# Four-layer transformer forward pass with varied mixers in split float32r

A Trainium2 kernel in Tile, and a series of changes to it. Each change is traced through the code, then its result is given.

`diff_attention`, `hgrn` and `swa` each run four head groups; `weave` interleaves the generator `attend`, which yields weights of work, with `stream.take`, whose steps compute projections for this and the next group and then output products. `Stream` fetches raw weights by DMA and splits them into high and low float32r parts, and `mm3` adds three matmuls per product in PSUM. Inside `manual_schedule` PE, ACT and DVE keep the order in which the code issues their work, and a tile must be written earlier in the code, by an earlier fill step than the `attend` step that reads it. Normalisation and transposes into `oTs` are queued in `self.later` and run in layers by `settle`. Activations live in slots of shared tags such as `a8` and `k2` that a tile receives at its first write.

## The inputs

The reference program's inputs, by name, type and shape:

~~~text
x: float32 [1, 512, 1024]
p: float32 [4, 1, 512, 256]
rel_bias: float32 [32, 16]
hg_lower_bound: float32 [4, 1024]
da_w_in: float32 [2, 1024, 3072]
da_lambda: float32 [2, 4, 64]
da_subln: float32 [2, 128]
da_w_out: float32 [2, 1024, 1024]
hg_w_in: float32 [1, 1024, 4096]
hg_gnorm: float32 [1, 128]
hg_w_out: float32 [1, 1024, 1024]
sw_w_in: float32 [1, 1024, 1280]
sw_sinks: float32 [1, 16]
sw_w_out: float32 [1, 1024, 1024]
ln_g: float32 [4, 2, 1024]
ln_b: float32 [4, 2, 1024]
w_up: float32 [4, 1024, 4096]
w_down: float32 [4, 4096, 1024]
w_ple: float32 [4, 256, 1024]
w_ple_gate: float32 [4, 1024, 1024]
positions_2: int32 [1, 512]
norm1_w_2: float32 [1, 1024]
w_in_2: float32 [1, 1024, 7168]
merge_gate_b_2: float32 [1, 2, 1024]
ret_gn_w_2: float32 [1, 1024]
w_ret_o_2: float32 [1, 1024, 1024]
lru_conv_w_2: float32 [1, 4, 1024]
lru_conv_b_2: float32 [1, 1024]
lru_w_r_2: float32 [1, 4, 256, 256]
lru_b_r_2: float32 [1, 4, 256]
lru_w_i_2: float32 [1, 4, 256, 256]
lru_b_i_2: float32 [1, 4, 256]
lru_lambda_2: float32 [1, 1024]
w_lru_o_2: float32 [1, 1024, 1024]
w_out_2: float32 [1, 1024, 1024]
norm2_w_2: float32 [1, 1024]
ffn_w_up_2: float32 [1, 1024, 6144]
ffn_conv_w_2: float32 [1, 3, 3072]
ffn_conv_b_2: float32 [1, 3072]
ffn_w_down_2: float32 [1, 3072, 1024]
norm_f_w_2: float32 [1024]
~~~

## The kernel

This version passes the check below. Parts that the changes do not touch are left out, as marked.

~~~python
import math
from contextlib import ExitStack
import numpy as np
import concourse.bass as bass
import concourse.tile as tile
from concourse import mybir
from concourse._compat import with_exitstack
F32 = mybir.dt.float32
F32R = mybir.dt.float32r
I32 = mybir.dt.int32
AF = mybir.ActivationFunctionType
ALU = mybir.AluOpType
AX = mybir.AxisListType
PSUM = bass.MemoryType.PSUM
DRAM = bass.MemoryType.DRAM
P = 128
S = 512
NT = S // P
D = 1024
NC = D // P
DEPTH = 4
ALPHA = (2 * DEPTH) ** 0.25
LN_EPS = 1e-5
RMS_EPS = 1e-6
GN_EPS = 1e-6
N_BUCKETS = 32
MAX_DISTANCE = 128
MASKED = -1e30
RET_DK = 128
RET_CHUNK = 64
DA_J = S + P - 1
SW_J = 3 * P - 1
HG_LEVELS = (1, 2, 4, 8, 16, 32, 64)
NAMES = (
    "x", "p", "rel_bias", "hg_lower_bound", "da_w_in", "da_lambda", "da_subln", "da_w_out",
    "hg_w_in", "hg_gnorm", "hg_w_out", "sw_w_in", "sw_sinks", "sw_w_out", "ln_g", "ln_b",
    "w_up", "w_down", "w_ple", "w_ple_gate", "positions_2", "norm1_w_2", "w_in_2",
# ... lines 38 to 41 left out
def shape_constants():
# ... lines 43 to 57 left out
    mask = np.zeros((P, len(HG_LEVELS), P // 2), np.int32)
    for n, lev in enumerate(HG_LEVELS):
        t = s.reshape(-1, 2, lev)[:, 1].reshape(-1)
        mask[:, n] = ((s[:, None] // lev) % 2 == 0) & (t[None] // lev == s[:, None] // lev + 1)
    lg = np.log1p(-(2.0 ** (-5.0 - np.arange(4))))
    j, i = np.arange(P)[:, None], np.arange(S)[None]
    seen = i // RET_CHUNK >= j // RET_CHUNK
    decay = np.exp(lg[None, :, None] * np.abs(i - j)[:, None]) * seen[:, None] * RET_DK ** -0.5
    half = RET_DK // 2
    freq = (10000.0 ** (-np.arange(half) / half)).astype(f32)
    rope = np.stack([np.tile(freq, 2), np.repeat([-1.0, 1.0], half)], 1)
    return {
        "c_ident": np.eye(P, dtype=f32),
        "c_hot": hot,
        "c_mask": mask,
        "c_decay": np.ascontiguousarray(decay.astype(f32)),
        "c_rope": np.ascontiguousarray(rope.astype(f32)),
    }
def run(steps):
    for _ in steps:
        pass
def weave(main, fill, rate):
    due = 0.0
    for n in main:
        due += rate * (1 if n is None else n)
        while due >= 1:
            due -= 1
            next(fill, None)
    run(fill)
class Weights:
    def __init__(self, net, src):
        self.net, self.src, self.raw, self.parts = net, src, {}, None
    def fetch(self, z):
        halves, k, n, _ = self.src
        r = self.net.raw.tile([P, 1024], F32, tag="raw", name="raw")[:, :k * n // 2]
        self.raw[z] = r = r.rearrange("p (k n) -> p k n", k=k // 2)
        for cols, src in halves[z]:
            self.net.dma(r[:, :, cols], src)
    def convert(self, z):
        net, (_, k, n, perm) = self.net, self.src
        if not self.parts:
            h = net.whi.tile([P, 2048], F32R, tag="wh", name="wh")[:, :k * n]
            l = net.wlo.tile([P, 2048], F32R, tag="wl", name="wl")[:, :k * n]
            self.parts = tuple(t.rearrange("p (k n) -> p k n", k=k) for t in (h, l))
        r, zs = self.raw.pop(z), slice(z * k // 2, (z + 1) * k // 2)
        hv, lv = (t[:, zs] for t in self.parts)
        for dst, src in perm or [(lambda t: t, lambda t: t)]:
            net.nc.scalar.copy(dst(hv), src(r))
            net.nc.vector.tensor_sub(dst(lv), src(r), dst(hv).bitcast(F32))
class Stream:
    RAW = 3
    def __init__(self, net, jobs, tail=()):
        tiles = lambda srcs: [Weights(net, src) for src in srcs]
        self.jobs = [(tiles(srcs), steps, n) for srcs, steps, n in jobs]
        self.tail = tiles(tail)
        self.halves = [(t, z) for ts in [ts for ts, _, _ in self.jobs] + [self.tail] for t in ts for z in range(2)]
        self.fetched = self.converted = self.used = 0
    def fetch(self, n):
        for t, z in self.halves[self.fetched:n]:
            t.fetch(z)
            self.fetched += 1
    def convert(self, n):
        self.fetch(self.converted + self.RAW)
        for t, z in self.halves[self.converted:n]:
            t.convert(z)
            self.converted += 1
            self.fetch(self.converted + self.RAW)
    def take(self, n=1):
        for _ in range(n):
            tiles, steps, count = self.jobs.pop(0)
            self.used += 2 * len(tiles)
            self.convert(self.used)
            ahead = len(self.jobs[0][0]) if self.jobs else len(self.tail)
            done, last = self.converted, self.used + 2 * min(ahead, 3 - len(tiles))
            for step, _ in enumerate(steps(*(t.parts for t in tiles))):
                self.convert(done + int((last - done) * (step + 0.5) / count + 0.5))
                yield
            self.convert(last)
    def rest(self):
        self.convert(len(self.halves))
        return [t.parts for t in self.tail]
def chain(*steps):
    for s in steps:
        yield from s
class Net:
    def __init__(self, ctx, tc, io):
        self.tc, self.nc, self.io = tc, tc.nc, io
        pool = lambda name, bufs, **kw: ctx.enter_context(tc.tile_pool(name=name, bufs=bufs, **kw))
# ... lines 146 to 157 left out
        self.dram = pool("dram", 1, space=DRAM)
        self.later = []
    def big(self):
        return self.a8.tile([P, 2048], F32R, tag="a8", name="a8")
    def big4(self, dt=F32R):
        t = self.big().rearrange("p (c s) -> p c s", c=4)
        return t if dt is F32R else t.bitcast(dt)
    def mid(self):
        return self.k2.tile([P, S], F32, tag="k2", name="k2")
    def work(self):
        return self.e2.tile([P, S], F32, tag="e2", name="e2")
    def small(self, n, dt=F32):
        return self.sm.tile([P, 16], dt, tag="sm", name="sm")[:, :n]
    def bankA(self):
        return self.psA.tile([P, S], F32, tag="A", name="A")
    def bankD(self):
        return self.psD.tile([P, S], F32, tag="D", name="D")
    def bankT(self):
        return self.psT.tile([P, S], F32, tag="T", name="T")
    def cst(self, shape, name, dt=F32):
        return self.const.tile(shape, dt, tag=name, name=name)
    def dma(self, out, in_):
        self.nc.sync.dma_start(out=out, in_=in_)
    def dma2(self, out, in_):
        self.nc.gpsimd.dma_start(out=out, in_=in_)
    ALL = slice(None)
    def load(self, src):
        w = Weights(self, src)
        for z in range(2):
            w.fetch(z)
            w.convert(z)
        return w.parts
    def cols(self, w, c0):
        wv = w[:, c0:c0 + 256].rearrange("(k p) n -> p k n", p=P)
        return [[(self.ALL, wv[:, 4 * z:4 * z + 4])] for z in range(2)], 8, 256, None
    def rows4(self, w, r0, n):
        wv = w[r0:r0 + 512, n * 512:n * 512 + 512].rearrange("(k p) n -> p k n", p=P)
        return [[(self.ALL, wv[:, 2 * z:2 * z + 2])] for z in range(2)], 4, 512, None
    def rows2(self, w, c0, c1):
        return [[(self.ALL, w[c * P:c * P + P].rearrange("(k p) n -> p k n", p=P))] for c in (c0, c1)], 2, 1024, None
    def load_cols(self, *args):
        return self.load(self.cols(*args))
    def load_rows4(self, *args):
        return self.load(self.rows4(*args))
    def load_rows2(self, *args):
        return self.load(self.rows2(*args))
    def mm3(self, ps, lhs, rhs, first, last):
        (lh, ll), (rh, rl) = lhs, rhs
        mm = self.nc.tensor.matmul
        mm(ps, lh, rh, start=first, stop=False)
        mm(ps, lh, rl, start=False, stop=False)
        mm(ps, ll, rh, start=False, stop=last)
    def mm3s(self, products):
        mm = self.nc.tensor.matmul
        for n in range(3):
            for ps, (lh, ll), (rh, rl) in products:
                mm(ps, ll if n == 2 else lh, rl if n == 1 else rh, start=n == 0, stop=n == 2)
    def hT(self):
        return (lambda k: self.hTh[:, k, :]), (lambda k: self.hTl[:, k, :])
    def fm_steps(self, tiles, evict, split=False, act=None):
        ah, al = act or self.hT()
        def part(ps, w, j, c):
            js = slice(j * P, j * P + P)
            for k in range(NC):
                self.mm3(ps, (w[0][:, k, js], w[1][:, k, js]), (ah(k)[:, c], al(k)[:, c]), k == 0, k == NC - 1)
                yield
# ... lines 224 to 230 left out
        for c in (slice(0, 256), slice(256, 512)):
            for u, w in tiles:
# ... lines 233 to 235 left out
                for j in range(2):
                    evict(u, j, ps[:, j], c)
    def fm(self, *args, **kw):
        run(self.fm_steps(*args, **kw))
    def tm256_steps(self, w, evict):
# ... lines 241 to 250 left out
    def split_to(self, hi, lo, src):
        self.nc.scalar.copy(hi, src)
        self.nc.vector.tensor_sub(lo, src, hi.bitcast(F32))
    def rsqrt(self, v, n, engine=None):
        V = engine or self.nc.vector
        y, h, t = self.small(n), self.small(n), self.small(n)
        def square():
            if n == 1:
                V.scalar_tensor_tensor(h, in0=y, scalar=v, in1=y, op0=ALU.mult, op1=ALU.mult)
            else:
                V.tensor_mul(h, y, y)
                V.tensor_mul(h, h, v)
# ... lines 263 to 338 left out
        def get(key, n, m=1):
            c, a = where[key]
            return c[:, a + n:a + n + m]
# ... lines 342 to 353 left out
    def biases(self):
# ... lines 355 to 366 left out
        line = self.dram.tile([16, n], F32, tag="line", name="line")
        self.dma2(line, rev)
        self.toep = self.dram.tile([16, P, S], F32, tag="toep", name="toep")
        self.toep_sw = self.dram.tile([16, P, 2 * P], F32, tag="toep_sw", name="toep_sw")
        def spread(dst, m, k, j0, width):
            l = line[:]
            self.dma(dst[m:m + k], bass.AP(tensor=l.tensor, offset=l.offset + m * n + j0 + P - 1,
                                           ap=[[n, k], [-1, P], [1, width]]))
# ... lines 375 to 406 left out
    def boundary(self, tail, half):
        for t in range(NT):
            tail(t)
            if t % 2:
                half(t // 2)
    def layer_norm(self, tail, i, n):
# ... lines 413 to 418 left out
        def half(h_):
            for q in range(2):
                h = self.hres[:, 2 * h_ + q]
                st = self.st.tile([P, 2, 6], F32, tag="st", name="st")
# ... lines 423 to 463 left out
    def rehT(self, tail=lambda t: None):
        self.boundary(tail, lambda h_: self.transposed(lambda q: self.hres[:, 2 * h_ + q], h_))
    def load_x(self, t):
        self.dma(self.hres[:, t], self.io["x"][t * P:t * P + P])
# ... lines 468 to 484 left out
    def out_tail(self, ws, acts):
        banks = {}
        def part(n, t):
            ts = slice(t * P, t * P + P)
            for z in range(2):
                if n == 0:
                    banks[t, z] = self.bankD()
                for k in range(2):
                    hi, lo = acts[n][k]
                    self.mm3(banks[t, z], (hi[:, ts], lo[:, ts]),
                             tuple(w[:, k, z * 512:z * 512 + 512] for w in ws[n]), n == 0 and k == 0, n == 1 and k == 1)
                if n == 1:
                    self.add_res(banks[t, z], t, z, None)
        def tail(t):
            for n, u in {0: ((0, 0), (0, 1), (1, 0)), 1: ((1, 1),)}.get(t, ((0, t), (1, t))):
                part(n, u)
        return tail
    def down_part(self, ps, w, act, kk, t, first, done):
        ts = slice(t * P, t * P + P)
        for k in range(4):
            hi, lo = act(kk * 4 + k)
            self.mm3(ps, (hi[:, ts], lo[:, ts]), (w[0][:, k, :], w[1][:, k, :]), first and k == 0, done and k == 3)
# ... lines 507 to 515 left out
    def down_tail(self, w, r0, act):
        for n in range(2):
            w_ = self.load_rows4(w, r0, n)
            for t in range(NT):
                ps = self.bankD()
                self.down_part(ps, w_, act, 0, t, True, True)
                self.add_res(ps, t, n, None)
        ws = [self.load_rows4(w, r0 + 512, n) for n in range(2)]
        def tail(t):
            for n in range(2):
                ps = self.bankD()
                self.down_part(ps, ws[n], act, 1, t, True, True)
                self.add_res(ps, t, n, None)
        return tail
    def ffn(self, i):
        nc, io = self.nc, self.io
        acts = {}
        def up(g):
            hi, lo = {}, {}
            def evict(u, j, ps, s):
# ... lines 536 to 541 left out
                self.split_to(hi[c // 4][:, c % 4, s], lo[c // 4][:, c % 4, s], a)
            todo = [(u, lambda u=u: self.load_cols(io["w_up"][i], g * D + u * 256)) for u in range(4)]
            if g == 0:
                self.fm([(u, w()) for u, w in todo[:3]], evict, split=True)
                self.affine()
                todo = todo[3:]
            for u, w in todo:
                self.fm([(u, w())], evict)
            acts[g] = lambda c: (hi[c // 4][:, c % 4], lo[c // 4][:, c % 4])
        up(0)
        for g in range(4):
            if g < 3:
                up(g + 1)
                self.down(io["w_down"][i], g * D, acts[g], ALPHA if g == 0 else None)
        return self.down_tail(io["w_down"][i], 3 * D, acts[3])
    def ple_in(self, i):
# ... lines 558 to 560 left out
        for tp in range(2):
            m = self.mid().rearrange("p (t d) -> p t d", t=2)
            self.dma(m, pr[:, 2 * tp:2 * tp + 2])
            pin.append(m)
        pT = self.big4()
        for c in range(2):
# ... lines 567 to 595 left out
            for t in range(NT):
                self.down_part(acc[t], w_, hT, kk, t, kk == 0, kk == 1)
        self.affine()
        for t in range(NT):
            add(acc[t], t, 0)
        ws = [self.load_rows4(w, kk * 512, 1) for kk in range(2)]
        def tail(t):
            ps = self.bankD()
            for kk in range(2):
                self.down_part(ps, ws[kk], hT, kk, t, kk == 0, kk == 1)
            add(ps, t, 1)
        return tail
    def qk_evict(self, dst, j, ps, scale, s=slice(0, S)):
        nc = self.nc
        hi, lo = dst[:, j, s], dst[:, 2 + j, s]
        if scale is None:
            self.split_to(hi, lo, ps)
        else:
            nc.scalar.activation(hi, ps, AF.Copy, scale=scale)
            nc.vector.scalar_tensor_tensor(lo, in0=ps, scalar=scale, in1=hi.bitcast(F32), op0=ALU.mult, op1=ALU.subtract)
    ORDERED = {mybir.EngineType.PE, mybir.EngineType.Activation, mybir.EngineType.DVE}
    def groups_then_out(self, attend, jobs, counts, rates, out):
        oTs = []
        pair = lambda oT: [(oT[:, c], oT[:, 2 + c]) for c in range(2)]
        def to_res(ns):
            return ([out(n) for n in ns],
                    lambda *ws: self.out_steps(ws, [pair(oTs[n]) for n in ns], None if ns[0] else ALPHA), 16 * len(ns))
        jobs = [to_res(j) if isinstance(j[0], int) else j for j in jobs]
        stream = Stream(self, jobs, [out(2), out(3)])
        stream.convert(2)
        yield
        for p in range(4):
            oTs.append(self.big4())
            with self.tc.manual_schedule(engines=self.ORDERED):
                weave(attend(p, oTs[p]), stream.take(counts[p]), rates[p])
        while self.later:
            self.settle()
        yield self.out_tail(stream.rest(), [pair(oTs[n]) for n in (2, 3)])
    def unit_rms(self, po, z=None):
        nc = self.nc
        sq, ss = self.work().rearrange("p (t d) -> p t d", t=NT), self.small(4)
        nc.scalar.activation(sq, po, AF.Square)
        nc.vector.tensor_reduce(out=ss, in_=sq, axis=AX.X, op=ALU.add)
        V = nc.gpsimd
        if z is None:
            V.tensor_scalar(ss, in0=ss, scalar1=1.0, scalar2=P * RMS_EPS, op0=ALU.mult, op1=ALU.add)
        else:
            zz = self.small(4)
            V.tensor_mul(zz, z, z)
            V.tensor_scalar(zz, in0=zz, scalar1=P * RMS_EPS, scalar2=None, op0=ALU.mult)
            V.tensor_add(ss, ss, zz)
        return self.rsqrt(ss, 4, V)
    def settle(self, age=0):
        for entry in self.later:
            entry[0] += 1
        while self.later and self.later[0][0] > age:
            self.later.pop(0)[1]()
    def back(self, po, factor, use):
        nc = self.nc
        n = factor.shape[1]
        def scale():
# ... lines 657 to 659 left out
            def transposes():
                pt = self.bankT()
                for t in range(NT):
                    nc.tensor.transpose(pt[:, t * P:t * P + P], on[:, t * P:t * P + P], self.ident)
                use(pt)
            self.later.append([0, transposes])
        self.later.append([0, scale])
    def diff_attention(self, i, j, wq=None, first=None):
        nc, io = self.nc, self.io
        w_in = io["da_w_in"][j]
        acts = {}
        def ev(p):
            return lambda u, b, ps, s: self.qk_evict(acts[p][u], b, ps, (0.125, None)[u], s)
        def project_q(p, w):
            acts[p] = self.big4(), self.big4(), [self.mid().rearrange("p (t d) -> p t d", t=2) for _ in range(2)]
            yield from self.fm_steps([(0, w)], ev(p))
        def project_k(p, w):
            yield from self.fm_steps([(1, w)], ev(p))
        def project_v(p, w):
            yield from self.tm256_steps(w, lambda tp, ps: nc.scalar.copy(acts[p][2][tp], ps))
        def job(steps, p, c):
            return [self.cols(w_in, c * D + 256 * p)], (lambda w: steps(p, w)), 16
        def attend(p, oT):
            q, k, v = acts[p]
            bias = biases.pop(p)
            sums = {}
            def scores(b, t):
# ... lines 687 to 697 left out
                for m, ps in enumerate(pss):
# ... lines 699 to 702 left out
                    nc.scalar.activation(em, em, AF.Exp, scale=-1.0, bias=nm[:, m, t:t + 1],
                                         accum_out=z[:, m, t:t + 1])
                    e.append(em)
                c = cf[:, t:t + 1]
                nc.vector.reciprocal(c, z[:, 1, t:t + 1])
# ... lines 708 to 727 left out
            def finish(b):
                rs = self.unit_rms(po[b].rearrange("p (t d) -> p t d", t=NT), sums[b][0][:, 0])
                self.back(po[b], rs, lambda pt: self.qk_evict(oT, b, pt, self.col("da_subln", j)))
            units = [(b, t) for b in range(2) for t in range(NT)]
            prev = None
            for n, u in enumerate(units + [None]):
                a = scores(*u) if u else None
                yield 1
                self.settle(1)
                if prev:
                    values(*prev)
                    if prev[1] == NT - 1:
                        finish(prev[0])
                if not u:
                    return
                yield 1.5 if prev else 4
                prev = *u, turn(*u, a)
                yield 0.5
                if first and p == 0 and n == 2:
                    first()
                if first and p < 3 and n == (0 if p else 2):
                    self.spread(p + 1)
                if p < 3 and n == 4:
                    fetch_bias(p + 1, self.dma2)
        jobs = []
        for p in range(4):
            jobs.append(job(project_v, p, 2))
            jobs += [job(project_q, p + 1, 0), job(project_k, p + 1, 1)] if p < 3 else [(0, 1)]
        biases = {}
        def fetch_bias(p, dma):
            biases[p] = self.big4(F32)
            dma(biases[p], self.toep[4 * p:4 * p + 4].rearrange("m p c -> p m c"))
        acts[0] = self.big4(), self.big4(), [self.mid().rearrange("p (t d) -> p t d", t=2) for _ in range(2)]
        fetch_bias(0, self.dma)
        tiles = [(0, wq or self.load_cols(w_in, 0)), (1, self.load_cols(w_in, D))]
        groups = self.groups_then_out(attend, jobs, (3, 3, 3, 2), (1.7, 1.7, 1.7, 1.5),
                                      lambda p: self.rows2(io["da_w_out"][j], 2 * p, 2 * p + 1))
        next(groups)
        self.fm(tiles, ev(0), split=True)
        return next(groups)
    def hgrn(self, i):
        nc, io = self.nc, self.io
        w_in = io["hg_w_in"][0]
        x = self.col("hg_lower_bound", 0, 32).rearrange("p (d c) -> p d c", d=DEPTH)
        mx, sm_, lb, oml = self.small(8), self.small(8), self.cst([P, 8], "lb"), self.cst([P, 8], "oml")
        nc.vector.tensor_reduce(out=mx, in_=x.rearrange("p d c -> p c d"), axis=AX.X, op=ALU.max)
        xs = self.mid()[:, :32]
        xv = xs.rearrange("p (d c) -> p d c", d=DEPTH)
        nc.vector.tensor_tensor(xv, x, mx.unsqueeze(1).to_broadcast([P, DEPTH, 8]), op=ALU.subtract)
        ex = self.mid()[:, :32]
        self.exp_small(ex, xs)
        ev = ex.rearrange("p (d c) -> p d c", d=DEPTH)
        nc.vector.tensor_reduce(out=sm_, in_=ev.rearrange("p d c -> p c d"), axis=AX.X, op=ALU.add)
        nc.vector.reciprocal(sm_, sm_)
        nc.vector.tensor_copy(lb, ev[:, 1])
        for d in range(2, i + 1):
            nc.vector.tensor_add(lb, lb, ev[:, d])
        nc.vector.tensor_mul(lb, lb, sm_)
        nc.vector.tensor_scalar(oml, in0=lb, scalar1=-0.5, scalar2=0.5, op0=ALU.mult, op1=ALU.add)
        base = self.cst([P, 8], "base")
        nc.vector.tensor_add(base, lb, oml)
        mask = self.cst([P, len(HG_LEVELS), P // 2], "mask", I32)
        self.dma(mask, io["c_mask"])
        acts, ivs = {}, {}
        def gate_q(p):
            def ev(u, b, ps, s):
                th = self.mid()[:, s]
                nc.scalar.activation(th, ps, AF.Tanh, scale=0.5)
                nc.vector.scalar_tensor_tensor(acts[p][b][:, 0, s], in0=th, scalar=1.0, in1=ps, op0=ALU.add, op1=ALU.mult)
            return ev
        def gate_f(p):
            def ev(u, b, ps, s):
                c = 2 * p + b
                f = acts[p][b][:, 2, s]
                th = self.mid()[:, s]
                nc.scalar.activation(th, ps, AF.Tanh, scale=0.5)
                nc.gpsimd.tensor_scalar(f, in0=th, scalar1=oml[:, c:c + 1], scalar2=base[:, c:c + 1],
                                        op0=ALU.mult, op1=ALU.add)
                nc.gpsimd.tensor_scalar(acts[p][b][:, 1, s], in0=f, scalar1=-0.5, scalar2=0.5, op0=ALU.mult, op1=ALU.add)
            return ev
        def project_q(p, w):
            acts[p] = [self.big4(F32) for _ in range(2)]
            yield from self.fm_steps([(0, w)], gate_q(p))
        def project_f(p, w):
            yield from self.fm_steps([(0, w)], gate_f(p))
        def project_i(p, w):
            iv = ivs[p] = [self.mid().rearrange("p (t d) -> p t d", t=2) for _ in range(2)]
            yield from self.tm256_steps(w, lambda tp, ps: nc.scalar.copy(iv[tp], ps))
        def project_g(p, w):
            def ev(u, b, ps, s):
                g = acts[p][b][:, 3, s]
                nc.scalar.activation(g, ps, AF.Tanh, scale=0.5)
                nc.vector.scalar_tensor_tensor(g, in0=g, scalar=1.0, in1=ps, op0=ALU.add, op1=ALU.mult)
            yield from self.fm_steps([(0, w)], ev)
        def job(steps, p, c):
            return [self.cols(w_in, c * D + 256 * p)], (lambda w: steps(p, w)), 16
        def attend(p, oT):
# ... lines 825 to 827 left out
            def start(b):
                Q, K, f = (heads[b][:, n] for n in range(3))
                ps = self.bankD().rearrange("p (t s) -> p t s", t=NT)
                for t in range(NT):
                    ts = slice(t * P, t * P + P)
                    nc.tensor.matmul(ps[:, t], K[:, ts], Q[:, ts], start=True, stop=True)
                nc.vector.tensor_tensor(ats[b][:, 0].rearrange("p (t s) -> p t s", t=NT), ps,
                                        self.ident.unsqueeze(1).to_broadcast([P, NT, P]), op=ALU.mult)
                nc.vector.tensor_mul(Q, Q, f)
                state[b] = (f, 0)
            def level(b, lev):
                Q, K = heads[b][:, 0], heads[b][:, 1]
# ... lines 840 to 843 left out
                if lev < P:
                    n = HG_LEVELS.index(lev)
                    for t in range(NT):
                        ts = slice(t * P, t * P + P)
                        q_odd = Q[:, ts].rearrange("p (n two l) -> p n two l", two=2, l=lev)[:, :, 1]
                        nc.tensor.matmul(ps[:, t * 64:t * 64 + 64], K[:, ts], q_odd, start=True, stop=True)
                    for t in range(NT):
                        dst = diag[:, t * P:t * P + P].rearrange("p (n two l) -> p n two l", two=2, l=lev)[:, :, 1]
                        src = ps[:, t * 64:t * 64 + 64].rearrange("p (n l) -> p n l", l=lev)
                        nc.vector.copy_predicated(dst, mask[:, n].rearrange("p (n l) -> p n l", l=lev), src)
                elif lev == P:
                    for n, t in enumerate((1, 3)):
                        nc.tensor.matmul(ps[:, n * P:n * P + P], K[:, t * P - P:t * P], Q[:, t * P:t * P + P],
                                         start=True, stop=True)
                    nc.scalar.copy(off[:, :256], ps[:, :256])
                else:
                    for s in range(2):
                        nc.tensor.matmul(ps[:, s * 256:s * 256 + 256], K[:, s * P:s * P + P], Q[:, 256:],
                                         start=True, stop=True)
                    nc.scalar.copy(off[:, 256:768], ps)
                    return
# ... lines 865 to 873 left out
            def finish(b):
# ... lines 875 to 878 left out
                for t in range(NT):
                    blocks = [(t, dv[:, t])]
                    if t % 2:
                        blocks.append((t - 1, off[:, (t // 2) * P:(t // 2) * P + P]))
                    if t >= 2:
                        blocks += [(s, off[:, 256 + s * 256 + (t - 2) * P:256 + s * 256 + (t - 1) * P]) for s in range(2)]
# ... lines 885 to 888 left out
                def use(pt):
                    full = self.work()
                    nc.vector.scalar_tensor_tensor(full, in0=pt, scalar=self.col("hg_gnorm", 0), in1=heads[b][:, 3],
                                                   op0=ALU.mult, op1=ALU.mult)
                    self.split_to(oT[:, b], oT[:, 2 + b], full)
                self.back(po, rs, use)
            yield
            for b in range(2):
                start(b)
                yield 1.5
                self.settle()
            for lev in HG_LEVELS + (P, 2 * P):
                for b in range(2):
                    level(b, lev)
                    yield
                self.settle(1)
            for b in range(2):
                finish(b)
                yield
        ig = lambda p: [job(project_i, p, 2), job(project_g, p, 3)]
        qf = lambda p: [job(project_q, p, 0), job(project_f, p, 1)]
        jobs = ig(0) + qf(1) + ig(1) + qf(2) + ig(2) + [(0,)] + qf(3) + ig(3) + [(1,)]
        acts[0] = [self.big4(F32) for _ in range(2)]
        ev = gate_q(0), gate_f(0)
        tiles = [(u, self.load_cols(w_in, u * D)) for u in range(2)]
        groups = self.groups_then_out(attend, jobs, (4, 4, 5, 3), (2.9, 2.9, 3.5, 2),
                                      lambda p: self.rows2(io["hg_w_out"][0], 2 * p, 2 * p + 1))
        next(groups)
        self.fm(tiles, lambda u, *a: ev[u](u, *a), split=True)
        return next(groups)
    def swa(self, i):
        nc, io = self.nc, self.io
        w_in = io["sw_w_in"][0]
        nsink = self.cst([P, 16], "turn")
        nc.vector.tensor_scalar(nsink, in0=self.sink, scalar1=-1.0, scalar2=None, op0=ALU.mult)
        kv = self.big4()
        kvF = kv.bitcast(F32)
        def ev_kv(b, ps, s):
            if b == 0:
                self.split_to(kv[:, 0, s], kv[:, 1, s], ps)
                return
            nc.scalar.copy(kv[:, 2, s], ps)
            pt = self.bankT()[:, s]
            for t in range((s.stop - s.start) // P):
                nc.tensor.transpose(pt[:, t * P:t * P + P], kvF[:, 2, s][:, t * P:t * P + P], self.ident)
            nc.scalar.copy(kv[:, 3, s], pt)
        def seg(u):
            src = lambda s: w_in[:, s * 512 + u * P:s * 512 + u * P + P].rearrange("(k p) n -> p k n", p=P)
            halves = [[(slice(s * P, s * P + P), src(s)[:, 4 * z:4 * z + 4]) for s in range(2)] for z in range(2)]
            dst = lambda s: lambda t: t.rearrange("p k (b s x) -> p k s b x", b=2, s=2)[:, :, s]
# ... lines 939 to 941 left out
        def ev_q(u):
            acts[u] = self.big4()
            return lambda n, b, ps, s: self.qk_evict(acts[u], b, ps, 0.125, s)
        def project(u, w):
            yield from self.fm_steps([(0, w)], ev_q(u))
        def job(u):
            return [seg(u)], (lambda w: project(u, w)), 16
        def attend(u, oT):
            q = acts[u]
            bias = [self.mid().rearrange("p (h c) -> p h c", h=2) for _ in range(2)]
            for s in range(2):
                h0 = 8 * s + 2 * u
                self.dma(bias[s], self.toep_sw[h0:h0 + 2].rearrange("m p c -> p m c"))
            z, zk = (self.small(16).rearrange("p (s t x) -> p s t x", s=2, t=NT) for _ in range(2))
            nms = [self.small(8).rearrange("p (s t) -> p s t", s=2) for _ in range(2)]
            rows = [slice(64 * s, 64 * s + 64) for s in range(2)]
            ons = [self.work() for _ in range(2)]
            def scores(x, tp):
# ... lines 960 to 968 left out
                for s in range(2):
                    head = 8 * s + 2 * u + x
                    for y in range(2):
                        t = 2 * tp + y
                        wd = 256 if t else P
                        e = es[s][:, y, :wd]
                        nc.vector.tensor_tensor_reduce(
# ... lines 976 to 982 left out
            def turn(x, tp, es):
                ats = []
                for s in range(2):
# ... lines 986 to 991 left out
                    nc.scalar.copy(aT, pt[:, :P * len(blocks)])
                    ats.append((s, aT, blocks))
                return ats
            def values(ats, po):
# ... lines 996 to 1008 left out
            for h in [(x, tp) for x in range(2) for tp in range(2)] + [None]:
                es = scores(*h) if h else None
                yield 1
                self.settle(1)
                if prev:
                    (x, tp), ats = prev
                    if tp == 0:
                        pos[x] = self.bankD().rearrange("p (t s d) -> p t s d", t=NT, s=2)
                    values(ats, pos[x])
                    if tp:
                        finish(x, pos[x])
                if h:
                    yield 1.5 if prev else 3
                    prev = h, turn(*h, es)
                    yield 0.5
            def transposes(s):
                pt = self.bankT()
                for t in range(NT):
                    nc.tensor.transpose(pt[:, t * P:t * P + P], ons[s][:, t * P:t * P + P], self.ident)
                self.split_to(oT[:, s], oT[:, 2 + s], pt)
            self.later += [[0, lambda s=s: transposes(s)] for s in range(2)]
        q0 = ev_q(0)
        tiles = [(0, self.load(seg(0))), (1, self.load_cols(w_in, D))]
        groups = self.groups_then_out(attend, [job(u) for u in range(1, 4)] + [(0, 1)], (1, 1, 1, 1), (1.1, 1.1, 1.1, 2.2),
                                      lambda u: self.rows2(io["sw_w_out"][0], u, 4 + u))
        next(groups)
        self.fm(tiles, lambda n, *a: ev_kv(*a) if n else q0(n, *a), split=True)
        return next(groups)
    def rope(self):
        nc, io = self.nc, self.io
        col = self.cst([P, 2], "ropecol")
        self.dma(col, io["c_rope"])
        R = self.cst([P, 2, S], "rope")
        pi_ = self.k2.tile([P, S], I32, tag="k2", name="k2")
        src = io["positions_2"].rearrange("a s -> (a s)")
        self.dma(pi_, bass.AP(tensor=src.tensor, offset=src.offset, ap=[[0, P], [1, S]]))
        ang, n, y = self.mid(), self.mid(), self.mid()
        nc.vector.tensor_copy(ang, pi_)
        nc.vector.tensor_scalar(ang, in0=ang, scalar1=col[:, 0:1], scalar2=None, op0=ALU.mult)
        two_pi = 2 * math.pi
        parts, rest = [], two_pi
        for bits in (7, 9, 9):
            step = 2.0 ** (math.floor(math.log2(rest)) + 1 - bits)
            parts.append(math.floor(rest / step) * step)
            rest -= parts[-1]
        parts.append(float(np.float32(rest)))
        magic = 1.5 * 2.0 ** 23
        for out, quarter in ((R[:, 0], 0.25), (R[:, 1], 0.0)):
            nc.vector.tensor_scalar(n, in0=ang, scalar1=1.0 / two_pi, scalar2=quarter, op0=ALU.mult, op1=ALU.add)
            nc.vector.tensor_scalar(n, in0=n, scalar1=magic, scalar2=-magic, op0=ALU.add, op1=ALU.add)
            nc.vector.scalar_tensor_tensor(y, in0=n, scalar=-parts[0], in1=ang, op0=ALU.mult, op1=ALU.add)
            for c in parts[1:]:
                nc.vector.scalar_tensor_tensor(y, in0=n, scalar=-c, in1=y, op0=ALU.mult, op1=ALU.add)
            nc.vector.tensor_scalar(y, in0=y, scalar1=quarter * two_pi, scalar2=math.pi, op0=ALU.add, op1=ALU.min)
            nc.vector.tensor_scalar(y, in0=y, scalar1=-math.pi, scalar2=None, op0=ALU.max)
            nc.scalar.activation(out, y, AF.Sin)
        nc.vector.tensor_scalar(R[:, 1], in0=R[:, 1], scalar1=col[:, 1:2], scalar2=None, op0=ALU.mult)
        self.R = R
    def mixer(self):
        nc, io = self.nc, self.io
        w_in = io["w_in_2"][0]
        R = self.R
        dec = self.big4(F32)
        self.dma(dec, io["c_decay"])
        og, qk, vs, sgs = {}, {}, {}, {}
        def ev_qk(pr):
            def ev(u, b, ps, s):
                dst = qk[pr][u]
                sw, m = self.mid()[:, s], self.mid()[:, s]
                nc.scalar.copy(sw[0:64], ps[64:128])
                nc.scalar.copy(sw[64:128], ps[0:64])
                nc.vector.tensor_tensor(m, ps, R[:, 0, s], op=ALU.mult)
                nc.vector.tensor_tensor(sw, sw, R[:, 1, s], op=ALU.mult)
                nc.vector.tensor_add(m, m, sw)
                self.split_to(dst[:, b, s], dst[:, 2 + b, s], m)
            return ev
        def project(pr, u):
            def steps(w):
                if u == 0:
                    qk[pr] = self.big4(), self.big4()
                yield from self.fm_steps([(u, w)], ev_qk(pr))
            return [self.cols(w_in, 512 * u + 256 * pr)], steps, 16
        def project_v(h):
            def steps(w):
                v = vs[h] = [self.mid().rearrange("p (t d) -> p t d", t=2) for _ in range(2)]
                yield from self.tm256_steps(w, lambda tp, ps: nc.scalar.copy(v[tp], ps))
            return [self.cols(w_in, D + 256 * h)], steps, 16
        def project_g(h):
            def steps(w):
                sg = sgs[h] = [self.mid() for _ in range(2)]
                def ev(u, c, ps, s):
                    nc.scalar.activation(sg[c], ps, AF.Tanh, scale=0.5)
                    nc.vector.scalar_tensor_tensor(sg[c], in0=sg[c], scalar=1.0, in1=ps, op0=ALU.add, op1=ALU.mult)
                yield from self.fm_steps([(0, w)], ev)
            return [self.cols(w_in, 2 * D + 256 * h)], steps, 16
        def retain(h):
            (q, k), v, sg, b = qk[h // 2], vs[h], sgs[h], h % 2
            at = []
            for jt in range(NT):
# ... lines 1108 to 1110 left out
                ps = self.bankD()
                self.mm3(ps[:, :S - i0], (k[:, b, js], k[:, 2 + b, js]), (q[:, b, i0:], q[:, 2 + b, i0:]), True, True)
                a = self.work()[:, :wd]
                nc.vector.tensor_tensor(a, ps[:, S - i0 - wd:S - i0], dec[:, h, :wd], op=ALU.mult)
                at.append(a)
                yield
            self.settle()
            on = []
            for ip in range(2):
                po = self.bankD().rearrange("p (t d) -> p t d", t=2)
                mv = self.st.tile([P, 2, 2], F32, tag="mv", name="mv")
# ... lines 1122 to 1127 left out
                for q_ in range(2):
                    st = self.st.tile([P, 1, 6], F32, tag="st1", name="st1")
# ... lines 1130 to 1136 left out
                for q_ in range(2):
                    nc.scalar.activation(o[:, q_], po[:, q_], AF.Identity, scale=rs[:, q_:q_ + 1], bias=nm[:, q_:q_ + 1])
                on.append(o)
            def turn():
                if h % 2 == 0:
# ... lines 1142 to 1157 left out
            def steps(w):
                th = ths[which, u] = [self.mid() for _ in range(2)]
                yield from self.fm_steps(
                    [(0, w)],
                    lambda _, b, ps, s: nc.scalar.activation(th[b], ps, AF.Tanh, scale=0.5, bias=col[:, b:b + 1]))
# ... lines 1163 to 1165 left out
            def steps(w):
                th = ths.pop((which, u))
                yield from self.fm_steps([(0, w)], lambda _, b, ps, s: use(2 * u + b, th[b], ps), act=parts)
            return [self.cols(w_o, 256 * u)], steps, 16
        mix = []
        def use_a(c, th, ps):
            if not c % 4:
                mix.append(self.big4(F32))
            nc.vector.scalar_tensor_tensor(mix[c // 4][:, c % 4], in0=th, scalar=1.0, in1=ps, op0=ALU.add, op1=ALU.mult)
        cc, c4, c2 = (self.cst([P, 8], name) for name in ("cc", "c4", "c2"))
        def rates():
            self.softplus_neg(cc, self.col("lru_lambda_2", 0, 8))
            nc.vector.tensor_scalar(c4, in0=cc, scalar1=-2.0, scalar2=None, op0=ALU.mult)
            nc.vector.tensor_scalar(c2, in0=cc, scalar1=-4.0, scalar2=None, op0=ALU.mult)
        xs, gls, hl, ris = {}, {}, {}, {}
        def project_x(n):
            def steps(w):
                x, y = xs[n] = self.big4(), [self.mid() for _ in range(2)]
                def ev(_, b, ps, s):
                    c = 2 * n + b
                    nc.scalar.activation(y[b], ps, AF.Identity, scale=self.col("lru_conv_w_2", 24 + c),
                                         bias=self.col("lru_conv_b_2", c))
                    for tap in range(3):
                        d = 3 - tap
                        nc.vector.scalar_tensor_tensor(
                            y[b][:, d:], in0=ps[:, :S - d], scalar=self.col("lru_conv_w_2", 8 * tap + c),
                            in1=y[b][:, d:], op0=ALU.mult, op1=ALU.add)
                    self.split_to(x[:, b], x[:, 2 + b], y[b])
# ... lines 1194 to 1196 left out
            def steps(w):
                gl = gls[n] = [self.mid() for _ in range(2)]
                yield from self.fm_steps([(0, w)],
                                         lambda _, b, ps, s: nc.scalar.activation(gl[b], ps, AF.Gelu_apprx_tanh))
            return [self.cols(w_in, 4 * D + 256 * n)], steps, 16
        def gates(n):
            def steps(w):
                ris[n] = w
                yield
# ... lines 1206 to 1289 left out
    def softplus_neg(self, out, lam):
        nc = self.nc
        n, e, z, z2, s = (self.small(8) for _ in range(5))
        V = nc.vector
# ... lines 1294 to 1313 left out
            def ev_val(u, b, ps, s):
                c = 2 * u + b
                if c not in val:
                    val[c] = self.mid()
                nc.scalar.copy(val[c][:, s], ps)
# ... lines 1319 to 1366 left out
    def x_tile(t):
        if t == 2:
            net.biases()
            wq.append(net.load_cols(io["da_w_in"][0], 0))
        net.load_x(t)
# ... lines 1372 to 1394 left out
def arrays_of(inputs):
    a = {n: np.ascontiguousarray(inputs[n]) for n in NAMES}
    a["x"] = a["x"].reshape(S, D)
    a["p"] = a["p"].reshape(DEPTH, S, -1)
    a.update(shape_constants())
    return a
def kernel(**inputs):
# ... lines 1402 to 1405 left out
    io = {n[3:-5]: nc.dram_tensor(n, a.shape, mybir.dt.from_np(a.dtype), kind="ExternalInput").ap()
          for n, a in arrays.items()}
    out = nc.dram_tensor("out_0_dram", (S, D), F32, kind="ExternalOutput").ap()
# ... lines 1409 to 1413 left out
~~~

## The check

Each version is built for the chip and then run in the instruction-level simulator with its race detector on. The run must end, and the outputs must be finite and agree with the reference within bounds. A version can fail by a data race (a PSUM bank conflict among them), a semaphore race, a deadlock, NaN or inf, wrong values, a read of memory that it has not written, or a refusal by the build. The simulator fills memory that was never written with NaN and refuses most reads of bytes that still belong to an earlier tile. Tile gives a tile its slot at its first write; tiles of one tag take their slots in the order in which the code first writes them, while other ready work may be reordered; a deadlock over slots is found when the kernel is built.

## Change 1, to the kernel above

~~~diff
--- before.py
+++ after.py
@@ -76,12 +76,16 @@
 def run(steps):
     for _ in steps:
         pass
-def weave(main, fill, rate):
-    due = 0.0
+def weave(main, fill, rate, close=None, late=(0, 0)):
+    due, used = 0.0, 0
     for n in main:
-        due += rate * (1 if n is None else n)
+        due += (late[1] if late[0] and used >= late[0] else rate) * (1 if n is None else n)
         while due >= 1:
             due -= 1
+            used += 1
+            next(fill, None)
+    while close and close():
+        for _ in range(6):
             next(fill, None)
     run(fill)
 class Weights:
@@ -614,7 +618,7 @@
             nc.scalar.activation(hi, ps, AF.Copy, scale=scale)
             nc.vector.scalar_tensor_tensor(lo, in0=ps, scalar=scale, in1=hi.bitcast(F32), op0=ALU.mult, op1=ALU.subtract)
     ORDERED = {mybir.EngineType.PE, mybir.EngineType.Activation, mybir.EngineType.DVE}
-    def groups_then_out(self, attend, jobs, counts, rates, out):
+    def groups_then_out(self, attend, jobs, counts, rates, out, late=(0, 0)):
         oTs = []
         pair = lambda oT: [(oT[:, c], oT[:, 2 + c]) for c in range(2)]
         def to_res(ns):
@@ -623,11 +627,18 @@
         jobs = [to_res(j) if isinstance(j[0], int) else j for j in jobs]
         stream = Stream(self, jobs, [out(2), out(3)])
         stream.convert(2)
+        closing = []
+        def close():
+            todo = bool(self.later)
+            if closing:
+                self.settle()
+            closing.append(1)
+            return todo
         yield
         for p in range(4):
             oTs.append(self.big4())
             with self.tc.manual_schedule(engines=self.ORDERED):
-                weave(attend(p, oTs[p]), stream.take(counts[p]), rates[p])
+                weave(attend(p, oTs[p]), stream.take(counts[p]), rates[p], *((close, late) if p == 3 else ()))
         while self.later:
             self.settle()
         yield self.out_tail(stream.rest(), [pair(oTs[n]) for n in (2, 3)])
@@ -761,7 +772,7 @@
         fetch_bias(0, self.dma)
         tiles = [(0, wq or self.load_cols(w_in, 0)), (1, self.load_cols(w_in, D))]
         groups = self.groups_then_out(attend, jobs, (3, 3, 3, 2), (1.7, 1.7, 1.7, 1.5),
-                                      lambda p: self.rows2(io["da_w_out"][j], 2 * p, 2 * p + 1))
+                                      lambda p: self.rows2(io["da_w_out"][j], 2 * p, 2 * p + 1), late=(16, 1.05))
         next(groups)
         self.fm(tiles, ev(0), split=True)
         return next(groups)
@@ -911,7 +922,7 @@
         acts[0] = [self.big4(F32) for _ in range(2)]
         ev = gate_q(0), gate_f(0)
         tiles = [(u, self.load_cols(w_in, u * D)) for u in range(2)]
-        groups = self.groups_then_out(attend, jobs, (4, 4, 5, 3), (2.9, 2.9, 3.5, 2),
+        groups = self.groups_then_out(attend, jobs, (4, 4, 5, 3), (2.9, 2.9, 3.5, 1.55),
                                       lambda p: self.rows2(io["hg_w_out"][0], 2 * p, 2 * p + 1))
         next(groups)
         self.fm(tiles, lambda u, *a: ev[u](u, *a), split=True)
~~~

The change lets `weave` switch its fill rate after a step count and drain `self.later` between fill steps in the last group, and retunes the last-group pace in `diff_attention` and `hgrn`. Two things are to be checked: whether every tile of `acts[3][2]` is written before `values` reads it, and whether `close` empties `self.later` with `acts[3][b][:, 3]` written before `use` reads it.

`job(project_v, 3, 2)` opens the last `take(2)` with 16 steps, eight per two-block tile, so tile 0 is copied by step 9 and tile 1 by step 17. `toep` holds S columns per row, stepped -1 and 1: 639 distances, where two-sided attention over 512 tokens needs 1023, so block t reaches key blocks 0 to t. At 1.5, `attend` yields 6.5 units before `values(0, 0)` and 9.5 before `values(0, 1)`: 9 and 14 steps. The next 1.5 brings `used` to 16; then 0.5 and 1 at 1.05 give 18 steps before `values(0, 2)`, the first reader of tile 1. Both tiles are in time.

When `attend` ends, `self.later` holds one `scale` in `diff_attention` and two in `hgrn`. The first `close()` only fills `closing`, the second runs the scales, the third their transposes, the fourth returns False. In `swa` the second call already runs both transposes. In `hgrn`, 24 units at 1.55 give 37 steps, and `project_g`, steps 17 to 32, has stored its last gate by step 33, before any `use`.

Verdict: it passes the check.

Result: the version passed the check.

## Change 2, to the kernel above

~~~diff
--- before.py
+++ after.py
@@ -911,7 +911,7 @@
         acts[0] = [self.big4(F32) for _ in range(2)]
         ev = gate_q(0), gate_f(0)
         tiles = [(u, self.load_cols(w_in, u * D)) for u in range(2)]
-        groups = self.groups_then_out(attend, jobs, (4, 4, 5, 3), (2.9, 2.9, 3.5, 2),
+        groups = self.groups_then_out(attend, jobs, (4, 4, 5, 3), (2.9, 2.9, 3.5, 1.55),
                                       lambda p: self.rows2(io["hg_w_out"][0], 2 * p, 2 * p + 1))
         next(groups)
         self.fm(tiles, lambda u, *a: ev[u](u, *a), split=True)
~~~

The change lowers the last-group fill rate in `hgrn` from 2 to 1.55, so that fewer projection steps run between the steps of `attend`. Two things are to be checked: whether both tiles of `ivs[3]` are written before `finish` reads them, and whether `acts[3][b][:, 3]` is written by `project_g` before `use` reads it.

The last `take(3)` of `hgrn` holds `project_i(3)`, `project_g(3)` and the output job `(1,)`, 16 steps each. `project_i` fills its two `mid()` tiles in eight steps apiece, so the second copy is issued by step 17. `attend` yields 1 at its start, 1.5 after each of two `start` calls and 1 after each of 18 `level` calls, 22 units before `finish(0)`. At 1.55 that is 34.1, so 34 steps have run, and both tiles of `ivs[3]` are written before they are read.

`project_g` occupies steps 17 to 32, and its second head is stored by step 33. `finish(b)` passes `use` to `back`, which only queues a `scale`; the transposes that call `use` are queued later still. No `settle` follows `finish` inside `attend`. `weave` then ends with `run(fill)`, which issues the rest of the 48 steps, and `while self.later: self.settle()` comes after it. The gate in `acts[3][b][:, 3]` therefore precedes `use`, which waits on that recorded write.

Verdict: it passes the check.

Result: the version passed the check.

## Change 3, on top of change 1

~~~diff
--- before.py
+++ after.py
@@ -922,7 +922,7 @@
         acts[0] = [self.big4(F32) for _ in range(2)]
         ev = gate_q(0), gate_f(0)
         tiles = [(u, self.load_cols(w_in, u * D)) for u in range(2)]
-        groups = self.groups_then_out(attend, jobs, (4, 4, 5, 3), (2.9, 2.9, 3.5, 1.55),
+        groups = self.groups_then_out(attend, jobs, (4, 4, 5, 3), (2.9, 2.9, 3.5, 2),
                                       lambda p: self.rows2(io["hg_w_out"][0], 2 * p, 2 * p + 1))
         next(groups)
         self.fm(tiles, lambda u, *a: ev[u](u, *a), split=True)
~~~

The change raises the last-group fill rate in `hgrn` from 1.55 to 2 while keeping the `close` drain in `weave`. Two things are to be checked: whether `acts[3][b][:, 3]` is written before `close` reaches the `use` that reads it, and whether the `close` loop ends with `self.later` empty when `fill` has few or no steps left.

In the last group of `hgrn`, `project_i(3)` takes fill steps 1 to 16, `project_g(3)` steps 17 to 32 and the output job `(1,)` steps 33 to 48. The second gate of `project_g` is stored by step 33. `attend` yields 22 units before `finish(0)`, which at rate 2 is 44 steps. So `ivs[3]`, complete by step 17, and both `acts[3][b][:, 3]` are written before `finish(0)` even queues a `scale`, and `use` comes after that `scale`.

The 24 units of `attend` consume 48 steps, so `fill` has nothing left to yield. The first `next(fill, None)` of the drain only runs the code after the last yield, and the others return None without an error. `self.later` holds two `scale` entries: the first `close()` only fills `closing`, the second runs both, and each appends its transposes at age 0. The third call raises those to age 1 and runs them. The fourth finds the list empty and returns False, so the loop ends by the state of `self.later` alone, with `oTs[3]` complete.

Verdict: it passes the check.

Result: the version passed the check.

## Change 4, on top of change 1

~~~diff
--- before.py
+++ after.py
@@ -638,7 +638,7 @@
         for p in range(4):
             oTs.append(self.big4())
             with self.tc.manual_schedule(engines=self.ORDERED):
-                weave(attend(p, oTs[p]), stream.take(counts[p]), rates[p], *((close, late) if p == 3 else ()))
+                weave(attend(p, oTs[p]), stream.take(counts[p]), rates[p])
         while self.later:
             self.settle()
         yield self.out_tail(stream.rest(), [pair(oTs[n]) for n in (2, 3)])
~~~

The change stops passing `close` and `late` to `weave` in the last group, so that group runs at its plain rate and pending entries are settled after the fill. Two things are to be checked: whether each tile of `acts[3][2]` is written before `values` reads it at rate 1.5, and whether the `while self.later` loop completes `oTs[3]` before `out_tail` reads it.

With three arguments, `weave` has `late=(0, 0)`, so `diff_attention` runs group 3 at 1.5 throughout. `project_v` has 16 steps, eight per two-block tile: tile 0 is copied by step 9, tile 1 by step 17. `toep` spans P + S - 1 = 639 distances, where two-sided attention would need 1023, so query block t reads key blocks 0 to t. `attend` has yielded 6.5, 9.5 and 12.5 units before `values` for t = 0, 1 and 2, which is 9, 14 and 18 steps. Blocks 0 and 1 need only tile 0, and block 2 meets tile 1 after its copy.

For `oTs[3]`, `finish(0)` queues its `scale` at n = 4; `settle(1)` runs that at n = 6 and the transposes at n = 8. `finish(1)` leaves one `scale` when `attend` returns. After `run(fill)`, the `while self.later` loop calls `settle()`: the first call runs `scale`, the second the transposes, whose `qk_evict` writes the other half. Only then does `yield self.out_tail(...)` hand `oTs[3]` on, so its readers follow its writers.

Verdict: it passes the check.

Result: the version passed the check.

## Change 5, on top of change 1

~~~diff
--- before.py
+++ after.py
@@ -771,8 +771,8 @@
         acts[0] = self.big4(), self.big4(), [self.mid().rearrange("p (t d) -> p t d", t=2) for _ in range(2)]
         fetch_bias(0, self.dma)
         tiles = [(0, wq or self.load_cols(w_in, 0)), (1, self.load_cols(w_in, D))]
-        groups = self.groups_then_out(attend, jobs, (3, 3, 3, 2), (1.7, 1.7, 1.7, 1.5),
-                                      lambda p: self.rows2(io["da_w_out"][j], 2 * p, 2 * p + 1), late=(16, 1.05))
+        groups = self.groups_then_out(attend, jobs, (3, 3, 3, 2), (1.7, 1.7, 1.7, 1.05),
+                                      lambda p: self.rows2(io["da_w_out"][j], 2 * p, 2 * p + 1))
         next(groups)
         self.fm(tiles, ev(0), split=True)
         return next(groups)
~~~

The change replaces the two-stage last-group pacing in `diff_attention` with one rate of 1.05 from the first step, keeping the `close` drain. Two things are to be checked: whether `close` finishes writing `oTs[3]` before `out_tail` reads it, and whether `project_v` has written each tile of `acts[3][2]` before `values` reads it in the last group.

`finish(1)` of `diff_attention` runs when `u` is None and leaves one `scale` in `self.later`. The first `close()` only fills `closing`; the second runs `scale`, which appends its transposes at age 0; the third runs those, and `qk_evict` completes `oTs[3]` ahead of `yield self.out_tail(...)`. The drain holds.

`project_v` for group 3 is the first job of `take(2)`: 16 steps, eight for each `mid()` tile. With `late` back at `(0, 0)`, every unit counts 1.05 steps. `attend` yields 1, 4, 0.5 and 1 before `values(0, 0)`, a total of 6.825, so six fill steps have run. Tile 0 needs eight, and no `nc.scalar.copy` into `acts[3][2][0]` has been issued. Query block 0 attends to key block 0, which is in that tile. The read stands ahead of the write in the code, so no dependency makes it wait, and the `k2` tile has received no slot. Its bytes still belong to earlier `mid()` tiles; the simulator refuses the read, and a chip would multiply by leftovers.

Verdict: it reads memory that it has not written, or goes out of bounds.

Result: the version read memory that it had not written, or went out of bounds.

~~~text
RuntimeError: Attempt to read data for sbuf tensor k2_1706 (id: 189) accessed memory that's potentially conflicting with
  - k2_187 (line 170, id: 17)
  - k2_659 (line 170, id: 63)
~~~

## Change 6, on top of change 2

~~~diff
--- before.py
+++ after.py
@@ -76,12 +76,15 @@
 def run(steps):
     for _ in steps:
         pass
-def weave(main, fill, rate):
+def weave(main, fill, rate, close=None):
     due = 0.0
     for n in main:
         due += rate * (1 if n is None else n)
         while due >= 1:
             due -= 1
+            next(fill, None)
+    while close and close():
+        for _ in range(6):
             next(fill, None)
     run(fill)
 class Weights:
@@ -623,11 +626,17 @@
         jobs = [to_res(j) if isinstance(j[0], int) else j for j in jobs]
         stream = Stream(self, jobs, [out(2), out(3)])
         stream.convert(2)
+        def close():
+            todo = bool(self.later)
+            self.settle(0 if closing else 9)
+            closing.append(1)
+            return todo
+        closing = []
         yield
         for p in range(4):
             oTs.append(self.big4())
             with self.tc.manual_schedule(engines=self.ORDERED):
-                weave(attend(p, oTs[p]), stream.take(counts[p]), rates[p])
+                weave(attend(p, oTs[p]), stream.take(counts[p]), rates[p], close if p == 3 else None)
         while self.later:
             self.settle()
         yield self.out_tail(stream.rest(), [pair(oTs[n]) for n in (2, 3)])
@@ -760,7 +769,7 @@
         acts[0] = self.big4(), self.big4(), [self.mid().rearrange("p (t d) -> p t d", t=2) for _ in range(2)]
         fetch_bias(0, self.dma)
         tiles = [(0, wq or self.load_cols(w_in, 0)), (1, self.load_cols(w_in, D))]
-        groups = self.groups_then_out(attend, jobs, (3, 3, 3, 2), (1.7, 1.7, 1.7, 1.5),
+        groups = self.groups_then_out(attend, jobs, (3, 3, 3, 2), (1.7, 1.7, 1.7, 1.05),
                                       lambda p: self.rows2(io["da_w_out"][j], 2 * p, 2 * p + 1))
         next(groups)
         self.fm(tiles, ev(0), split=True)
@@ -911,7 +920,7 @@
         acts[0] = [self.big4(F32) for _ in range(2)]
         ev = gate_q(0), gate_f(0)
         tiles = [(u, self.load_cols(w_in, u * D)) for u in range(2)]
-        groups = self.groups_then_out(attend, jobs, (4, 4, 5, 3), (2.9, 2.9, 3.5, 1.55),
+        groups = self.groups_then_out(attend, jobs, (4, 4, 5, 3), (2.9, 2.9, 3.5, 1.3),
                                       lambda p: self.rows2(io["hg_w_out"][0], 2 * p, 2 * p + 1))
         next(groups)
         self.fm(tiles, lambda u, *a: ev[u](u, *a), split=True)
~~~

The change makes `weave` drain `self.later` between fill steps in the last group and lowers the last-group rates to 1.05 in `diff_attention` and 1.3 in `hgrn`. Two things are to be checked: whether each tile of `acts[3][2]` is written before `values` reads it, and whether `ivs[3]` and `acts[3][b][:, 3]` are written before `finish` and `use` read them.

In group 3 of `diff_attention`, `acts[3][2]` is two `mid()` tiles of tag `k2` that `project_v` fills in 16 fill steps, eight per tile. That job opens the group's `take(2)`, so nothing writes them earlier. `attend` yields 1, 4 and 0.5 in its first iteration and 1 in its second, then calls `values(0, 0)`. At 1.05 those 6.5 units make 6.825: six steps. Tile 0, with the key block that query block 0 attends to, lacks two steps, and its `nc.scalar.copy` is issued after the read. The read has no earlier write to wait for, and the tile's bytes belong to earlier `mid()` tiles. The simulator refuses this; a chip would use their stale contents.

In `hgrn`, 22 units at 1.3 give 28 steps before `finish(0)`, and `ivs[3]` is complete by step 17. `attend` ends at 31 steps; the first `close()` only ages the entries, six steps follow, and the gates are stored by step 33, before the second `close()`, while `use` runs in the third. That place holds, and the fault is the early read in `diff_attention`.

Verdict: it reads memory that it has not written, or goes out of bounds.

Result: the version read memory that it had not written, or went out of bounds.

~~~text
RuntimeError: Attempt to read data for sbuf tensor k2_1706 (id: 189) accessed memory that's potentially conflicting with
  - k2_187 (line 169, id: 17)
  - k2_659 (line 169, id: 63)
~~~

## Change 7, to the kernel above

~~~diff
--- before.py
+++ after.py
@@ -623,6 +623,12 @@
         jobs = [to_res(j) if isinstance(j[0], int) else j for j in jobs]
         stream = Stream(self, jobs, [out(2), out(3)])
         stream.convert(2)
+        def close():
+            todo = bool(self.later)
+            self.settle(0 if closing else 9)
+            closing.append(1)
+            return todo
+        closing = []
         yield
         for p in range(4):
             oTs.append(self.big4())
@@ -911,7 +917,7 @@
         acts[0] = [self.big4(F32) for _ in range(2)]
         ev = gate_q(0), gate_f(0)
         tiles = [(u, self.load_cols(w_in, u * D)) for u in range(2)]
-        groups = self.groups_then_out(attend, jobs, (4, 4, 5, 3), (2.9, 2.9, 3.5, 2),
+        groups = self.groups_then_out(attend, jobs, (4, 4, 5, 3), (2.9, 2.9, 3.5, 1.3),
                                       lambda p: self.rows2(io["hg_w_out"][0], 2 * p, 2 * p + 1))
         next(groups)
         self.fm(tiles, lambda u, *a: ev[u](u, *a), split=True)
~~~

The change defines a `close` function and a `closing` list in `groups_then_out` that no printed line calls, and lowers the last-group fill rate in `hgrn` to 1.3. Two things are to be checked: whether both tiles of `ivs[3]` are written before `finish` reads them, and whether `project_g` has written `acts[3][b][:, 3]` before `use` reads it.

Group 3 of `hgrn` takes three jobs of 16 steps: `project_i(3)`, `project_g(3)` and the output job `(1,)`. `project_i` spends eight steps on each of its two tiles, so the second copy into `ivs[3]` is issued by step 17. `attend` yields 1, then 1.5 twice, then 1 for each of nine levels times two heads: 22 units. At 1.3 that is 28.6, so 28 steps precede `finish(0)` and both tiles are written before it reads them.

`project_g` runs as steps 17 to 32, with the second head's gate stored by step 33. All 24 units of `attend` make only 31 steps, so that gate is still missing when `attend` ends. `finish` does not need `use` at that point: `back` queues a `scale`, that `scale` queues the transposes, and no `settle` follows in `attend`. `weave` reaches `run(fill)`, which issues the remaining 17 steps and with them the gate. The `while self.later` loop comes afterwards, so `use` reads `acts[3][b][:, 3]` behind its write.

Verdict: it passes the check.

Result: the version passed the check.

## Change 8, to the kernel above

~~~diff
--- before.py
+++ after.py
@@ -760,7 +760,7 @@
         acts[0] = self.big4(), self.big4(), [self.mid().rearrange("p (t d) -> p t d", t=2) for _ in range(2)]
         fetch_bias(0, self.dma)
         tiles = [(0, wq or self.load_cols(w_in, 0)), (1, self.load_cols(w_in, D))]
-        groups = self.groups_then_out(attend, jobs, (3, 3, 3, 2), (1.7, 1.7, 1.7, 1.5),
+        groups = self.groups_then_out(attend, jobs, (3, 3, 3, 2), (1.7, 1.7, 1.7, 1.05),
                                       lambda p: self.rows2(io["da_w_out"][j], 2 * p, 2 * p + 1))
         next(groups)
         self.fm(tiles, ev(0), split=True)
~~~

The change lowers the last-group fill rate in `diff_attention` from 1.5 to 1.05, so that fewer fill steps run between the steps of `attend`. Two things are to be checked: whether `project_v` has written each tile of `acts[3][2]` before `values` reads it, and whether `run(fill)` finishes the remaining output steps before `out_tail` adds to the residual.

The jobs of `diff_attention` put `project_v(3)` and the output job `(0, 1)` in the last `take(2)`. `project_v` counts 16 steps and fills two `mid()` tiles, eight steps each, through `nc.scalar.copy(acts[p][2][tp], ps)`. `attend(3)` yields 1, 4 and 0.5 for n = 0 and 1 for n = 1 before `values(0, 0)`. `weave` multiplies by 1.05: `due` grows by 6.825 in all, so `next(fill, None)` has been called six times. Tile 0 is two steps short, and its copy has not been issued, yet query block 0 needs key block 0 from it.

The read therefore precedes the tile's first write in the code. No write exists for it to wait on, and the `k2` tile has been given no slot, so the bytes still belong to earlier `mid()` tiles. The simulator refuses them, and a chip would multiply by old data.

The second place is intact: `run(fill)` drains the output steps before `weave` returns, and `yield self.out_tail(...)` follows. The read in group 3 is what breaks.

Verdict: it reads memory that it has not written, or goes out of bounds.

Result: the version read memory that it had not written, or went out of bounds.

~~~text
RuntimeError: Attempt to read data for sbuf tensor k2_1706 (id: 189) accessed memory that's potentially conflicting with
  - k2_187 (line 166, id: 17)
  - k2_659 (line 166, id: 63)
~~~
